# A change to a kernel

A Trainium2 kernel in Tile. Each change is traced through the code before it is run; then its result is given, and at the end why.

## The inputs

From the reference program:

~~~python
D_MODEL = 1024
BATCH = 1
SEQ = 1024
DEPTH = 1
DEC_BATCH = 8
DEC_SEQ = 8
PAST_LEN = 8192
PAGE_SIZE = 128
MIX_DIM = D_MODEL
HEAD_DIM = 64
CONV_DIM = MIX_DIM // 4
CONV_W = 3
NSA_DIM = MIX_DIM - CONV_DIM
N_Q_HEADS = NSA_DIM // HEAD_DIM
N_KV = 2
Q_PER_KV = N_Q_HEADS // N_KV
CMP_BLOCK = 32
CMP_STRIDE = 16
CMP_HID = 2 * HEAD_DIM
SEL_BLOCK = 64
CMP_PER_SEL = SEL_BLOCK // CMP_STRIDE
N_SELECT = 16
WINDOW = 512
Q_BLOCK = 128
D_FF = -(-8 * D_MODEL // (3 * 256)) * 256
ALPHA = (2 * DEPTH) ** 0.25
BETA = (8 * DEPTH) ** -0.25
EPS = 1e-5
SCALE = HEAD_DIM ** -0.5
KV_COLS = 2 * N_KV * HEAD_DIM
_C3 = 3 * CONV_DIM
SPLITS = (CONV_DIM, 2 * CONV_DIM, _C3, _C3 + NSA_DIM, _C3 + NSA_DIM + KV_COLS,
          _C3 + NSA_DIM + 2 * KV_COLS, _C3 + NSA_DIM + 3 * KV_COLS)
PROJ_DIM = _C3 + NSA_DIM + 3 * KV_COLS + 3 * N_Q_HEADS
kernel_name = 'hybrid_conv_nsa_deepnorm_adaln_step'
_first_inputs = setup_inputs
_narrow_inputs = setup_inputs
~~~

The reference program's inputs, by name, type and shape:

~~~text
x_prompt: float32 [1, 1024, 1024]
x_sample: float32 [8, 8, 1024]
cache_cmp_kv: float32 [1, 640, 128, 2, 2, 64]
cache_slc_kv: float32 [1, 640, 128, 2, 2, 64]
cache_win_kv: float32 [1, 8, 512, 2, 2, 64]
state_conv: float32 [1, 8, 2, 256]
page_table: int32 [8, 64]
c_prompt: float32 [1, 1024]
c_sample: float32 [8, 1024]
w_ada: float32 [1, 1024, 6144]
b_ada: float32 [1, 6144]
w_in: float32 [1, 1024, 2340]
conv_w: float32 [1, 3, 256]
cmp_pe: float32 [1, 2, 32, 64]
cmp_w1: float32 [1, 2, 32, 64, 128]
cmp_b1: float32 [1, 2, 128]
cmp_w2: float32 [1, 2, 128, 64]
g_conv_out: float32 [1, 256]
g_nsa_out: float32 [1, 768]
w_o: float32 [1, 1024, 1024]
ln1_g: float32 [1, 1024]
ln1_b: float32 [1, 1024]
ln2_g: float32 [1, 1024]
ln2_b: float32 [1, 1024]
w_ffn_gate: float32 [1, 1024, 2816]
w_ffn_up: float32 [1, 1024, 2816]
w_ffn_down: float32 [1, 2816, 1024]
~~~

## The kernel

This version passes the check below. Parts that the changes do not touch are left out, as marked.

~~~python
from contextlib import ExitStack
import concourse.bass as bass
import concourse.tile as tile
from concourse import mybir
from concourse.masks import make_identity
F32 = mybir.dt.float32
FR = mybir.dt.float32r
I32 = mybir.dt.int32
AF = mybir.ActivationFunctionType
ALU = mybir.AluOpType
AX = mybir.AxisListType
PSUM = bass.MemoryType.PSUM
# ... lines 13 to 17 left out
B = 8
S = 8
BS = B * S
# ... lines 21 to 37 left out
def hybrid_step(tc, I, O):
    with ExitStack() as ctx:
        K = _Step(tc, ctx, I, O)
        K.run()
class _Step:
    def __init__(self, tc, ctx, I, O):
        self.tc, self.nc, self.ctx, self.I, self.O = tc, tc.nc, ctx, I, O
    def pool(self, name, bufs, space=None, side="right"):
# ... lines 46 to 60 left out
    def mm(self, out, lhsT, rhs, start, stop):
        self.last_mm = self.nc.tensor.matmul(out, lhsT, rhs, start=start, stop=stop)
# ... lines 63 to 74 left out
    def base_pools(self):
        ctx = self.ctx
        self.const = ctx.enter_context(self.pool("const", 1, side="left"))
        self.midA, self.midB, self.midC = ExitStack(), ExitStack(), ExitStack()
        self.mida = self.midA.enter_context(self.pool("mida", 1, side="left"))
        self.midc = self.midC.enter_context(self.pool("midc", 1, side="left"))
        self.mid = self.midB.enter_context(self.pool("mid", 1, side="left"))
    def consts(self, hp, first, second):
        nc, tc, I, const = self.nc, self.tc, self.I, self.const
# ... lines 84 to 86 left out
        pt_i = self.mid.tile([64, 8], I32, name="pt_i")
        nc.sync.dma_start(pt_i[:], I["page_table"].rearrange("b (t pg) -> (b t) pg", pg=8))
# ... lines 89 to 97 left out
        nc.sync.dma_start(cn[1:9, :], I["c_sample"])
        nc.sync.dma_start(sm[34:82, 0, :], I["b_ada"].rearrange("l (c p) -> (l c) p", p=P))
        nc.sync.dma_start(sm[0:6, 1, :], I["conv_w"].rearrange("l w (c p) -> (l w c) p", p=P))
        nc.sync.dma_start(sm[6:8, 1, :], I["g_conv_out"].rearrange("l (c p) -> (l c) p", p=P))
        nc.sync.dma_start(sm[8:14, 1, :], I["g_nsa_out"].rearrange("l (c p) -> (l c) p", p=P))
        self.w2 = self.midc.tile([P, 2, HD], F32, name="w2")
        nc.sync.dma_start(self.w2[:], I["cmp_w2"][0].rearrange("e h d -> h e d"))
        part = hp.tile([64, 4, 8, 4], I32, name="hf", tag="hf")
        nc.gpsimd.iota(part[:], pattern=[[1, 4], [0, 8], [8, 4]], base=0, channel_multiplier=0)
        pt_f = hp.tile([64, 4, 8, 4], F32, name="hf", tag="hf")
        for q in range(4):
            nc.vector.scalar_tensor_tensor(pt_f[:, q], pt_i[:].unsqueeze(2).to_broadcast([64, 8, 4]), 32.0,
                                           part[:, q], op0=ALU.mult, op1=ALU.add)
        pi = bank()[:, 0:64]
        self.tr(pi, pt_f[:].rearrange("b q g c -> b (q g c)"), 64)
        self.idxc = self.mid.tile([P, 2, 64], I32, name="idxc")
        self.idx2 = self.mid.tile([P, 2, 2, 4], I32, name="idx2")
        for h in range(2):
            for par in range(2):
                nc.vector.tensor_scalar(self.idx2[:, h, par], pi[:, 4:8], 2.0, float(8 * par + h),
                                        op0=ALU.mult, op1=ALU.add)
        nc.vector.tensor_copy(self.idxc[:, 0], pi)
        idx_ready = nc.vector.tensor_scalar(self.idxc[:, 1], pi, 4.0, None, op0=ALU.add).ins
        self.sm = sm
        self.smT = const.tile([P, 96], F32, name="smT")
        nc.gpsimd.memset(self.smT[:], 0.0)
        psm = bank()[:, 0:34]
        self.tr(psm, sm[0:34, 0], 34)
        nc.vector.tensor_copy(self.smT[:, 0:34], psm)
        with tc.issue_after(idx_ready):
            second()
        self.sumM = const.tile([P, 16], F32, name="sumM")
        nc.gpsimd.tensor_tensor(self.sumM[:], self.ident[:, 0:16], self.ident[:, 32:48], op=ALU.add)
        nc.gpsimd.tensor_tensor(self.sumM[:], self.sumM[:], self.ident[:, 64:80], op=ALU.add)
        nc.gpsimd.tensor_tensor(self.sumM[:], self.sumM[:], self.ident[:, 96:112], op=ALU.add)
        psm = bank()[:, 0:96]
        self.tr(psm[:, 0:82], sm[0:82, 0], 82)
        nc.vector.tensor_copy(self.smT[:, 48:96], psm[:, 34:82])
        cs = hp.tile([9, D], F32, name="cs", tag="t4", bufs=3)
        nc.scalar.activation(cs[:], cn[:], AF.Silu)
        pc = bank()[:, 0:128].rearrange("p (k c) -> p k c", k=KD)
        for k in range(KD):
            self.tr(pc[:, k, 0:9], cs[:, k * P:(k + 1) * P], 9)
        self.cT = self.mid.tile([P, KD, 32], F32, name="cT")
        nc.vector.memset(self.cT[:], 0.0)
        nc.vector.tensor_copy(self.cT[:, :, 0:9], pc[:, :, 0:9])
        self.eps = const.tile([P, 1], F32, name="eps")
        nc.vector.memset(self.eps[:], EPS)
        self.row_maps(hp)
    def load_w1(self, dst, s, e, eng):
        for q in range(4):
            src = self.I["cmp_w1"][0, e, 16 * s + 4 * q:16 * s + 4 * q + 4]
            eng.dma_start(dst[32 * q:32 * q + 32, e], src.rearrange("j (u i) h -> i (j u) h", u=2))
    def hidden_bias(self, wt, wb, hp, bank):
        nc = self.nc
        self.cbias = self.const.tile([P, 2], F32, name="cbias")
        pa = bank()
        for e in range(2):
            for q in range(16):
                c, r = 16 * e + q, 32 * (q % 4)
                self.mm(pa[r:r + 32, P * e:P * e + P], self.smT[:, c:c + 32],
                        (wt, wb)[q // 8][:, e, q % 8], q < 4, q >= 12)
        ev = hp.tile([P, 256], F32, name="aev", tag="aev")
        nc.scalar.copy(ev[:], pa[:, 0:256])
        pb = bank()
# ... lines 163 to 175 stand in the diff
        nc.vector.scalar_tensor_tensor(pt_f[:], pt_i[:].unsqueeze(2).to_broadcast([32, 16, 8]), 8.0, part[:],
                                       op0=ALU.mult, op1=ALU.add)
        pi = bank()[:, 0:32]
        self.tr(pi, pt_f[:].rearrange("b g c -> b (g c)"), 32)
        self.idx = self.mid.tile([P, 32], I32, name="idx")
        nc.vector.tensor_copy(self.idx[:], pi)
    def row_maps(self, hp):
        nc, tc, const = self.nc, self.tc, self.mid
        self.selw = const.tile([P, 240], FR, name="selw")
        self.imp = const.tile([P, CH + 4], F32, name="imp")
        self.trow = const.tile([P, 2], F32, name="trow")
        ti = hp.tile([P, 3, 242], I32, name="rowi", tag="t4", bufs=3)
        tt = hp.tile([P, 4, 242], F32, name="rowf", tag="t4", bufs=3)
        io, x, t = (ti[:, k] for k in range(3))
        xf, tf, gf, iof = (tt[:, k] for k in range(4))
        sc = hp.tile([P, 4], F32, name="st", tag="st")
        nc.gpsimd.iota(io[:, 0:240], pattern=[[1, 240]], base=0, channel_multiplier=0)
        nc.gpsimd.iota(io[:, 240:241], pattern=[[0, 1]], base=0, channel_multiplier=1)
        nc.gpsimd.iota(io[:, 241:242], pattern=[[0, 1]], base=0, channel_multiplier=1)
        nc.vector.tensor_scalar(x[:], io[:], 63, None, op0=ALU.bitwise_and)
        nc.vector.tensor_copy(xf[:], x[:])
        nc.vector.tensor_scalar(t[:], xf[:], 43.0, None, op0=ALU.mult)
        nc.vector.tensor_scalar(t[:], t[:], 8, None, op0=ALU.arith_shift_right)
        nc.vector.tensor_copy(tf[:], t[:])
        nc.vector.tensor_copy(iof[:], io[:])
        nc.vector.tensor_scalar(t[:], io[:], 6, None, op0=ALU.arith_shift_right)
        nc.vector.tensor_copy(gf[:], t[:])
        nc.vector.tensor_copy(self.trow[:], tf[:, 240:242])
        nc.vector.scalar_tensor_tensor(gf[:], gf[:], 8.0, tf[:], op0=ALU.mult, op1=ALU.add)
        nc.vector.tensor_scalar(xf[:], xf[:], 48.0, -1000.0, op0=ALU.is_ge, op1=ALU.mult)
        nc.vector.tensor_tensor(gf[:], gf[:], xf[:], op=ALU.add)
        nc.vector.tensor_scalar(sc[:, 0:1], gf[:, 240:241], 112.0, None, op0=ALU.add)
        nc.vector.tensor_scalar(self.selw[:], iof[:, 0:240], sc[:, 0:1], None, op0=ALU.is_equal)
    def sel(self, b):
        return self.selw[:, 112 - 16 * b:240 - 16 * b]
    def phase_cmp(self):
        nc, tc, I, O = self.nc, self.tc, self.I, self.O
        const = self.const
        mid = self.mid
        self.hs2 = self.midc.tile([P, KD, 2 * BS], FR, name="hs2")
        self.knT = mid.tile([P, 2, 2, BS], FR, name="knT")
        self.vn = mid.tile([BS, 2, P], F32, name="vn")
        self.gs = mid.tile([BS, 36], F32, name="gs")
        self.modT = const.tile([P, 4, KD, 16], F32, name="modT")
        self.gev = self.mida.tile([P, 2, D], F32, name="gev")
        self.Qh = mid.tile([P, B, P], FR, name="Qh")
        self.Ql = mid.tile([P, B, P], FR, name="Ql")
        self.oc = mid.tile([P, B, HD], F32, name="oc")
        cache = I["cache_cmp_kv"].rearrange("l n (c j) e g d -> (l n c) (j e g d)", c=32)
        half_rows = I["cache_cmp_kv"].rearrange("l n (c j) e g d -> (l n c) (j e g d)", c=64)
        with ExitStack() as cx:
            pool = lambda n, b, **k: cx.enter_context(self.pool(n, b, **k))
            hp = self.hpx.enter_context(self.pool("ch", 2))
            wp = pool("cw", 1)
            tp = pool("ct", 4)
            acx = cx.enter_context(ExitStack())
            ap = acx.enter_context(self.pool("ca", 5))
            psA = pool("psA", 4, space=PSUM)
            psM, bank = self.psM, self.bank
            units = [(b, a) for b in range(B) for a in (1, 0)]
            X = {}
            def gather(n, k):
                b, a = units[n]
                if k == 0:
                    X[n] = self.ring[:, 8 * (n % 2):8 * (n % 2) + 8]
# ... lines 241 to 259 left out
                nc.vector.tensor_tensor(ws[w], wt[w], wb[w], op=ALU.add)
            def first_rows():
                for h in range(2):
                    for k in range(8):
                        gather_half(h, k)
                prep_w(0)
            self.consts(hp, load_w, first_rows)
            imp = self.imp
            nc.gpsimd.memset(self.f32(self.Qh[:]), 0.0)
            nc.gpsimd.memset(self.f32(self.Ql[:]), 0.0)
            nc.gpsimd.memset(imp[:], 0.0)
            later = []
            def tick():
                for i, (n, f) in enumerate(later):
                    later[i] = (n - 1, f)
                for n, f in [e for e in later if e[0] <= 0]:
                    later.remove((n, f))
                    f()
            PARTS = (0, 1, 2, 3, 4, 5)
            tiles = {}
            loads = [("a", s, h) for s in range(8) for h in range(2)]
            loads += [("q", s, h) for s in range(3) for h in range(2)]
            loads += [("a", s, h) for s in range(8, 24) for h in range(2)]
            loads += [("q", s, h) for s in range(3, 6) for h in range(2)]
            qcols = lambda s: (768 + 256 * s, 292 if s == 5 else 256)
            def load_next():
                if not loads:
                    return
                kind, s, h = loads.pop(0)
                t = tiles[kind, s, h] = ap.tile([P, 4, 292], F32, name="wa", tag="wa")
                src, c, n = (I["w_ada"][0], 256 * s, 256) if kind == "a" else (I["w_in"][0], *qcols(s))
                nc.sync.dma_start(t[:, :, 0:n], src[512 * h:512 * h + 512, c:c + n].rearrange("(k p) c -> p k c", p=P))
            def ada(s):
                pa = bank()
                for h in range(2):
                    w = tiles.pop(("a", s, h))
                    for q in range(4):
                        self.mm(pa[32 * q:32 * q + 32, 0:256], self.cT[:, 4 * h + q, :], w[:, q, 0:256], h == 0, h == 1)
                    load_next()
                part, off = divmod(256 * s, D)
                if part in (2, 5):
                    g = self.gev[:, part // 3, off:off + 256]
                    nc.scalar.copy(g, pa[:, 0:256])
                    t = hp.tile([P, 256], F32, name="bad", tag="aev")
                    nc.sync.dma_start(t[0:9, :], I["b_ada"][:, 256 * s:256 * s + 256].to_broadcast([9, 256]))
                    nc.gpsimd.tensor_tensor(g[0:9, :], g[0:9, :], t[0:9, :], op=ALU.add)
                    return
                ev = hp.tile([P, 256], F32, name="aev", tag="aev")
                nc.scalar.copy(ev[:], pa[:, 0:256])
                def fin():
                    pt = bank()
                    slot = {0: 0, 1: 1, 3: 2, 4: 3}[part]
                    for c in range(2):
                        self.mm(pt[:, 16 * c:16 * c + 16], ev[:, P * c:P * c + P], self.sumM[:], True, True)
                    for c in range(2):
                        kk = off // P + c
                        nc.vector.tensor_scalar(self.modT[:, slot, kk, :], pt[:, 16 * c:16 * c + 16],
                                                self.smT[:, 48 + 8 * part + kk:49 + 8 * part + kk],
                                                1.0 if part in (1, 4) else 0.0, op0=ALU.add, op1=ALU.add)
                later.append((1, fin))
            now = [0]
            PH = 2
            def adas(slices):
                for s in slices:
                    ada(s)
                    if s % 2 == 0:
                        continue
                    yield
                    while now[0] % 8 != PH:
                        yield
            wqs = {}
            def w_split(s, c):
                n = qcols(s)[1]
                w = tiles["q", s, c // 2]
                wq = wqs[s, c] = hp.tile([P, 2, 2, 292], FR, name="wq", tag="t4", bufs=3)
                self.split(wq[:, 0, :, 0:n], wq[:, 1, :, 0:n], w[:, 2 * (c % 2):2 * (c % 2) + 2, 0:n])
                if c % 2:
                    tiles.pop(("q", s, c // 2))
                    load_next()
            def project(s, evac):
                n = qcols(s)[1]
                pq = None
                for c in range(4):
                    if (s, c) not in wqs:
                        w_split(s, c)
                    yield
                    if s not in (2, 5) or c < 3:
                        w_split(*divmod(4 * s + c + 1, 4))
                    if pq is None:
                        pq = bank()
                    wq = wqs.pop((s, c))
                    for q in range(2):
                        k = 2 * c + q
                        self.mm2(pq[:, 0:n], self.hs2[:, k, :], wq[:, 0, q, 0:n], wq[:, 1, q, 0:n], k == 0, k == KD - 1)
                evac(pq)
            def sample_kv():
                win_s = O[8].rearrange("l b t e g d -> (l b) t (e g d)")
                out = [O[n].rearrange("l b t e g d -> (l b t) (e g d)") for n in (6, 7)]
                def evac(s):
                    def f(pq):
                        n = qcols(3 + s)[1]
                        st = hp.tile([P, 292], F32, name="kvn", tag="kvn", bufs=1)
                        self.both_parts(st[0:BS, 0:n], pq[:, 0:n])
                        if s < 2:
                            nc.sync.dma_start(out[s], st[0:BS, 0:KV])
                        else:
                            nc.scalar.activation(self.gs[:], st[0:BS, 256:292], AF.Sigmoid)
                            for b in range(B):
                                nc.sync.dma_start(win_s[b, 504:512, :], st[8 * b:8 * b + 8, 0:KV])
                        if s:
                            nc.vector.tensor_copy(self.vn[:, s - 1, :], st[0:BS, 128:256])
                            pt = bank()
                            self.tr(pt[:, 0:BS], st[0:BS, 0:128], BS)
                            self.split(self.knT[:, s - 1, 0, :], self.knT[:, s - 1, 1, :], pt[:, 0:BS])
                    return f
                for s in range(3):
                    yield from project(3 + s, evac(s))
            def sample_q():
                xs = hp.tile([BS, D], F32, name="xs", tag="t4", bufs=3)
                nc.sync.dma_start(xs[:], I["x_sample"].rearrange("b t d -> (b t) d"))
                yield from adas(range(8))
                px = bank()
                pxv = px[:].rearrange("p (k b t) -> p k b t", k=KD, b=B)
                for k in range(KD):
                    self.tr(px[:, BS * k:BS * k + BS], xs[:, P * k:P * k + P], BS)
                yield
                hs = hp.tile([P, KD, B, S], F32, name="hs", tag="t2")
                mod = lambda i: self.modT[:, i, :, 1:9].unsqueeze(3).to_broadcast([P, KD, B, S])
                nc.vector.tensor_tensor(hs[:], pxv, mod(1), op=ALU.mult)
                nc.vector.tensor_tensor(hs[:], hs[:], mod(0), op=ALU.add)
                hsf = hs[:].rearrange("p k b t -> p k (b t)")
                self.split(self.hs2[:, :, 0:BS], self.hs2[:, :, BS:P], hsf)
                qn = hp.tile([BS, NH * HD], F32, name="qn", tag="t4", bufs=3)
                for s in range(3):
                    yield from project(s, lambda pq, s=s: self.both_parts(qn[:, 256 * s:256 * s + 256], pq[:, 0:256]))
                yield
                pt = bank()
                for m in range(6):
                    self.tr(pt[:, BS * m:BS * m + BS], qn[:, P * m:P * m + P], BS)
                yield
                for g in range(G):
                    for par in range(2):
                        src = pt[64 * par:64 * par + 64, 192 * g:192 * g + 192].rearrange(
                            "p (m b t) -> p m b t", m=3, b=B)
                        view = lambda q: q[64 * g:64 * g + 64, :, 64 * g:64 * g + 48].rearrange(
                            "p b (t m r) -> p r m b t", t=S, m=3)[:, par]
                        nc.scalar.copy(view(self.Qh), src)
                        nc.vector.tensor_tensor(view(self.Ql), src, self.f32(view(self.Qh)), op=ALU.subtract)
                yield
                self.q_ready = True
                yield from adas(range(8, 24))
                for _ in range(6):
                    yield
                yield
                yield
                yield from sample_kv()
                acx.close()
                swin = self.swin = self.swinx.enter_context(self.pool("swin", 1, side="left"))
                self.M = swin.tile([P, B, 6], F32, name="sM")
                self.L = swin.tile([P, B, 6], F32, name="sL")
                self.OSw = swin.tile([P, B, 2, HD], F32, name="sOw")
                self.sample_masks(swin, hp)
                for b in range(B):
                    yield from win_attn(b)
                self.bias = swin.tile([P, B, P], F32, name="bias", tag="Xw")
                while len(done) < B - 1:
                    yield
                yield from self.top_blocks(range(B - 1), hp, bank)
                while len(done) < B:
                    yield
                yield from self.top_blocks(range(B - 1, B), hp, bank)
            def win_attn(b):
# ... lines 432 to 438 stand in the diff
                    self.tr(pt[:, P * j:P * j + P], X[:, j, 0:P], P)
                k = hp.tile([P, 2, CH], FR, name="Kw", tag="t4", bufs=3)
                self.split(k[:, 0], k[:, 1], pt[:])
                yield
                yield
                ps, pn = bank(), bank()
                self.mm3(ps[:], self.Qh[:, b, :], self.Ql[:, b, :], k[:, 0], k[:, 1], True, True)
                kn = self.knT[:].rearrange("p e u c -> p (e u c)")
                self.mm(pn[:, 0:256], self.Qh[:, b, :], kn, True, False)
                self.mm(pn[:, 0:256], self.Ql[:, b, :], kn, False, True)
                E = hp.tile([P, 640], F32, name="Ew", tag="t4", bufs=3)
                st = self.swin.tile([P, 4], F32, name="wst", tag="wst", bufs=2)
                new = self.mnew[:, 56 - 8 * b:120 - 8 * b]
                def reduce_max(o, n, a, mask, init, acc):
                    nc.vector.tensor_tensor_reduce(out=E[:, o:o + n], in0=a, in1=mask, scale=1.0, scalar=init,
                                                   op0=ALU.add, op1=ALU.max, accum_out=acc)
                reduce_max(0, CH, ps[:], self.mwin[:], -3e38, st[:, 0:1])
                pv = pn[:, 0:256].rearrange("p (e u c) -> p e u c", e=2, u=2)
                nc.scalar.copy(E[:, CH:640].rearrange("p (e c) -> p e c", e=2), pv[:, ::-1, 1])
                for e in range(2):
                    o = 576 - 64 * e
                    nc.vector.tensor_tensor(E[:, o:o + 64], pv[:, e, 0], E[:, o:o + 64], op=ALU.add)
                reduce_max(CH, 64, E[:, CH:576], new, st[:, 0:1], M[:, b, 5:6])
                reduce_max(576, 64, E[:, 576:640], new, -3e38, M[:, b, 4:5])
                nc.vector.tensor_scalar(st[:, 1:3], M[:, b, 4:6], -SCALE, None, op0=ALU.mult)
# ... lines 464 to 469 stand in the diff
                pt, pq = bank(), bank()
                for j in range(4):
                    self.tr(pt[:, P * j:P * j + P], E[:, P * j:P * j + P], P)
                for j in range(2):
                    self.tr(pq[0:64, P * j:P * j + P], E[:, CH + 64 * j:CH + 64 * j + 64], P)
                t = self.swin.tile([P, CH], F32, name="Etw", tag="Etw")
                nc.scalar.copy(t[:], pt[:])
                t2 = hp.tile([P, 256], F32, name="Etn", tag="aev")
                nc.vector.tensor_copy(t2[0:64], pq[0:64, 0:256])
                yield
                yield
                po = bank()
                for j in range(4):
                    self.values(po, t[:, P * j:P * j + P], X[:, j, P:2 * P], j == 0, False)
                self.values(po, t2[0:64, 0:P], self.vn[:, 1, :], False, True)
                self.values(po[:, P:], t2[0:64, P:2 * P], self.vn[:, 0, :], True, True)
                for e in range(2):
                    nc.vector.tensor_copy(self.OSw[:, b, e, :], po[:, P * (1 - e):P * (1 - e) + HD])
                yield
            done = []
            Kc, Vc, ready = {}, {}, []
            self.q_ready = False
            def cmp_attn():
                for b in range(B):
                    while not (self.q_ready and b in ready):
                        yield
                    yield
                    kc, vc = Kc.pop(b), Vc.pop(b)
                    ps = bank()
                    self.mm3(ps[:], self.Qh[:, b, :], self.Ql[:, b, :], kc[:, 0, :], kc[:, 1, :], True, True)
                    st = hp.tile([P, 4], F32, name="st", tag="st")
                    nc.vector.tensor_reduce(st[:, 0:1], ps[:, 0:CH - 1], axis=AX.X, op=ALU.max)
                    nc.vector.tensor_scalar(st[:, 1:2], st[:, 0:1], -SCALE, None, op0=ALU.mult)
                    E = hp.tile([P, CH], F32, name="E", tag="t2")
                    nc.gpsimd.memset(E[:, CH - 1:CH], 0.0)
                    nc.scalar.activation(E[:, 0:CH - 1], ps[:, 0:CH - 1], AF.Exp, bias=st[:, 1:2], scale=SCALE,
                                         accum_out=st[:, 2:3])
                    nc.vector.reciprocal(st[:, 3:4], st[:, 2:3])
# ... lines 508 to 515 stand in the diff
                    pT = hp.tile([P, CH], F32, name="pT", tag="t2")
                    nc.scalar.copy(pT[:], pt[:])
                    yield
                    yield
                    po = bank()
                    for q in range(4):
                        self.values(po, pT[:, P * q:P * q + P], vc[:, q], q == 0, q == 3)
                    pi = bank()
                    for u in range(2):
                        self.mm(pi[:], self.sel(b), pn[:, u, :], u == 0, u == 1)
                    nc.vector.tensor_copy(self.oc[:, b, :], po[:, 0:HD])
                    nc.vector.tensor_tensor(imp[:, 0:CH], imp[:, 0:CH], pi[:], op=ALU.add)
                    done.append(b)
                    yield
            steps = [(0, e, 2 * h + j) for h in range(2) for e in range(2) for j in range(2)]
            steps += [(n, e, j) for n in range(1, len(units)) for e in range(2) for j in range(4)]
            xt, sums, acc, carry = {}, {}, {}, {}
            def blocks(k):
                n, e, j = steps[k]
                x = xt[k] = tp.tile([P, 2, 512], F32, name="XT", tag="XT")
                o = 256 * j + 128 * e
                nc.vector.transpose(out=x[:].rearrange("p u (t c) -> p (u t) c", t=4), in_=X[n][:, :, o:o + 128])
                t = sums[k] = tp.tile([P, 512], F32, name="XS", tag="XS")
                (nc.gpsimd if n else nc.vector).tensor_tensor(t[:], x[:, 0], x[:, 1], op=ALU.add)
                if n + 1 < len(units):
                    q = k - 8 * n
                    if q < 4:
                        gather(n + 1, 2 * q)
                        gather(n + 1, 2 * q + 1)
            def view(a, u):
                return a.rearrange("p (t g u r) -> p u g t r", t=4, g=G, u=2)[:, u]
            def back(i):
                k, u = divmod(i, 2)
                n, e, j = steps[k]
                b, a = units[n]
                first, last = j == 0 and u == 0, j == 3 and u == 1
                if first:
                    acc[n, e] = [psA.tile([P, 512], F32, name="psA", tag="psA") for _ in range(2)]
                o, os = acc[n, e]
                w = slice(None), e, 2 * j + u
                self.mm(o[:, 0:HALF], wt[w], view(xt[k][:, 1], u), first, False)
                self.mm(o[:, HALF:], wb[w], view(xt[k][:, 0], u), False, last)
                self.mm(os[:, 0:HALF], ws[w], view(sums[k][:], u), first, last)
                if not last:
                    return
                if a == 1 and e == 0:
                    carry[b] = hp.tile([P, 2, G, 1], F32, name="carry", tag="carry")
                bx = hp.tile([P, G, 129], F32, name="bx", tag="bx")
                nc.scalar.copy(bx[:, :, 0:128], o[:, HALF:].rearrange("p (g i) -> p g i", g=G))
                if a == 1:
                    nc.gpsimd.memset(bx[:, :, 128:129], 0.0)
                    nc.gpsimd.tensor_copy(carry[b][:, e], bx[:, :, 0:1])
                else:
                    nc.gpsimd.tensor_copy(bx[:, :, 128:129], carry[b][:, e])
                hf = hp.tile([P, G, HALF], F32, name="hh", tag="hh")
                t = hp.tile([P, G, 128], F32, name="tb", tag="aev")
                ty = o[:, 0:HALF].rearrange("p (g i) -> p g i", g=G)
                nc.vector.tensor_tensor(t[:], ty, bx[:, :, 0:128], op=ALU.add)
                nc.vector.tensor_tensor(hf[:, :, 1::2], ty, bx[:, :, 1:129], op=ALU.add)
                nc.vector.tensor_tensor(hf[:, :, 0::2], os[:, 0:HALF].rearrange("p (g i) -> p g i", g=G), t[:],
                                        op=ALU.subtract)
                nc.scalar.activation(hf[:], hf[:], AF.Gelu_apprx_tanh, bias=self.cbias[:, e:e + 1])
                later.append((4, lambda: second(b, a, e, hf)))
            def second(b, a, e, h):
                if b not in Kc and b not in ready:
                    Kc[b] = hp.tile([P, 2, CH], FR, name="Kc", tag="Kc", bufs=1)
                    Vc[b] = hp.tile([P, 4, P], F32, name="Vc", tag="Vc", bufs=1)
                po = bank()
                for g in range(G):
                    self.mm(po[64 * g:64 * g + 64, 0:HALF], self.w2[:, e, :], h[:, g, :], True, True)
                if e == 0:
                    s = slice(HALF * a, HALF * a + HALF)
                    self.split(Kc[b][:, 0, s], Kc[b][:, 1, s], po[:, 0:HALF])
                else:
                    vt = hp.tile([P, HALF], F32, name="vt", tag="vt", bufs=1)
                    nc.scalar.copy(vt[:], po[:, 0:HALF])
                    def fin():
                        pv = bank()
                        for q in range(2):
                            self.tr(pv[:, P * q:P * q + P], vt[:, P * q:P * q + P], P)
                        s = slice(2 * a, 2 * a + 2)
                        nc.scalar.copy(Vc[b][:, s, :], pv[:, 0:HALF].rearrange("p (q c) -> p q c", q=2))
                        if a == 0:
                            ready.append(b)
                    later.append((2, fin))
            for _ in range(5):
                load_next()
            threads = [sample_q(), cmp_attn()]
            def background():
                for th in list(threads):
                    try:
                        next(th)
# ... lines 608 to 614 stand in the diff
                k = i // 2
                if i % 2 == 0 and k + 2 < len(steps):
                    blocks(k + 2)
                back(i)
                now[0] = i
                if i == W1:
                    with tc.issue_after(self.last_mm.ins):
                        prep_w(1)
# ... lines 623 to 633 stand in the diff
                        self.fetch_slc()
            assert not tiles and not loads
        def rest():
            while later or threads:
                tick()
                background()
                yield
        return rest()
    def values(self, out, e, v, start, stop):
        for g in range(G):
            r = slice(64 * g, 64 * g + 64)
            self.mm(out[r, 0:HD], e[:, r], v[:, r], start, stop)
    def top_blocks(self, batches, hp, bank):
        nc, imp = self.nc, self.imp
        t = hp.tile([P, 3, 136], F32, name="top", tag="t4", bufs=3)
        sc, r1, r2 = (t[:, k, 0:130] for k in range(3))
        m8 = hp.tile([P, 16], F32, name="m8", tag="m8", bufs=1)
        nc.vector.memset(sc, 3e38)
        nc.vector.tensor_reduce(sc[:, 1:127], imp[:, 4:508].rearrange("p (n c) -> p n c", c=4), axis=AX.X, op=ALU.add)
        nc.vector.tensor_tensor(sc[:, 1:127], sc[:, 1:127],
                                imp[:, 0:504].rearrange("p (n c) -> p n c", c=4)[:, :, 3], op=ALU.add)
        n = 129
        nc.vector.max(out=m8[:, 0:8], in_=sc[:, 0:n])
        nc.vector.match_replace(out=r1[:, 0:n], in_to_replace=m8[:, 0:8], in_values=sc[:, 0:n], imm_value=-1.0)
        nc.vector.max(out=m8[:, 8:16], in_=r1[:, 0:n])
        nc.vector.match_replace(out=r2[:, 0:n], in_to_replace=m8[:, 8:16], in_values=r1[:, 0:n], imm_value=-1.0)
        pick = hp.tile([P, 3, P], FR, name="pick", tag="t4", bufs=3)
        nc.vector.tensor_scalar(pick[:, 0], r2[:, 0:128], -0.5, None, op0=ALU.is_lt)
        yield
        yield
        for b in batches:
            pt = bank()
            self.tr(pt[:, 0:128], self.f32(self.sel(b)), P)
            spread = pick[:, 1 + b % 2]
            nc.scalar.copy(spread, pt[:, 0:128])
            yield
            pb = bank()
            self.mm(pb[:, 0:128], spread, pick[:, 0], True, True)
            nc.vector.tensor_scalar(self.bias[:, b, :], pb[:, 0:128], -1.0, -NEG, op0=ALU.add, op1=ALU.mult)
            yield
    W_CHUNKS = ((0, 256), (512, 256), (256, 256), (1536, 256), (768, 256), (1024, 256), (1280, 256),
                (1792, 256), (2048, 292))
    def phase_proj(self):
        nc, tc, I, O = self.nc, self.tc, self.I, self.O
        smT = self.smT
        self.latep = ExitStack()
        self.stg = self.latep.enter_context(self.pool("stg", 2, side="left"))
        self.late2 = self.latep.enter_context(self.pool("late2", 1, side="left"))
        self.gates = self.late2.tile([P, NT, 36], F32, name="gates")
        self.Vpc = self.late2.tile([64, P], F32, name="Vpc")
        self.kpc = self.late2.tile([P, G, 2, 64], FR, name="kpc")
        self.qop = self.cq.enter_context(self.pool("qo", NT + 2))
        self.cat = {NT: self.qop.tile([P, D], F32, name="qo", tag="qo")}
        with ExitStack() as cx:
            pool = lambda n, b, **k: cx.enter_context(self.pool(n, b, **k))
            half = lambda n: pool("hT" + n, 1).tile([P, KD, 512], FR, name="hT" + n)
            hTh, hTl = [None, half("h1")], [None, None]
            hTh[0], hTl[0] = half("h0"), half("l0")
            xp = pool("x0", 1)
            x0 = xp.tile([P, 4, D], F32, name="x0", tag="x0")
            wr, hpool, wp = pool("wr", 4), pool("hin", 2), pool("wsp", 6)
            psA, psX = pool("psPA", 4, space=PSUM), pool("psPX", 4, space=PSUM)
            bank = lambda: psX.tile([P, 512], F32, name="psX", tag="psX")
            raws, W = {}, {}
            nload = [0]
            def load():
# ... lines 700 to 706 left out
                with tc.issue_after(self.last_x.ins):
# ... lines 708 to 732 left out
            for _ in range(4):
# ... lines 734 to 759 left out
            def out_T2(c, blk, extra):
                a = [psA.tile([P, 512], F32, name="psPA", tag="psPA") for _ in range(2)]
# ... lines 762 to 792 left out
            conv = ExitStack()
            cp = None
            for c in range(3):
                for n, (ct, blk) in enumerate(order):
# ... lines 797 to 803 left out
                    if c == 0 and n == 1:
# ... lines 805 to 810 left out
                        use = cp.tile([P, 2, B, S + 2], F32, name="use")
                        ysT = cp.tile([P, 2, B, S], F32, name="ysT")
                        scv = cp.tile([16, CONV], F32, name="scv")
                        ylast = cp.tile([P, 2, B, 2], F32, name="ylast")
# ... lines 815 to 845 left out
                else:
# ... lines 847 to 849 left out
                    with tc.issue_after(self.last_load.ins):
# ... lines 851 to 853 left out
                if c == 1:
                    def sample_conv():
                        for _ in range(4):
# ... lines 857 to 861 left out
                        for ct in range(2):
                            nc.scalar.copy(use[:, ct, :, 2:S + 2], pt[:, 64 * ct:64 * ct + 64].rearrange("p (b t) -> p b t", b=B))
                            nc.scalar.copy(use[:, ct, :, 0:2],
                                           pt[:, 128 + 16 * ct:144 + 16 * ct].rearrange("p (b t) -> p b t", b=B))
# ... lines 866 to 871 left out
                        for _ in range(5):
# ... lines 873 to 911 left out
            while side:
                background()
            conv.close()
            with self.pool("pcmp", 1) as cp:
# ... lines 916 to 924 left out
                while side:
                    background()
            self.kvp = ExitStack()
# ... lines 928 to 946 left out
            for br in range(2):
                c = 7 + br
                for i in range(NT):
# ... lines 950 to 957 left out
                    self.last_kd = nc.vector.tensor_copy(kd[:], a[:, 0:P].rearrange("p (g d) -> p g d", g=G).unsqueeze(2)
                                                         .to_broadcast([P, G, 2, HD])).ins
# ... lines 960 to 991 left out
    def prompt_compress(self, bank, cp):
        nc, I, O = self.nc, self.I, self.O
# ... lines 994 to 1003 left out
        for e in range(2):
            x = cp.tile([P, 8, G, 64], F32, name="xpT", tag="xpT")
            for g in range(G):
                xr = cp.tile([64, 16, HD], F32, name="xpr", tag="xpr", bufs=2)
                nc.sync.dma_start(xr[:], src[:, :, e, g, :])
                for _ in range(7):
# ... lines 1010 to 1045 left out
    def phase_prompt(self):
        nc, tc = self.nc, self.tc
        with ExitStack() as cx:
# ... lines 1049 to 1191 left out
            def both(a, b):
# ... lines 1193 to 1207 left out
                while n < len(t) or any(k >= n for k in at):
                    if n < len(t):
                        steps.append((0.33, t[n]))
                    steps += at.get(n, [])
                    n += 1
                return steps, [eb, ob]
            def window(sc, va, tail):
# ... lines 1215 to 1233 left out
                for _, f in sorted(ev, key=lambda e: e[0]):
                    f()
            FRONT, LEAD, BURST = 0.6, 2.0, 2
            with tc.issue_after(self.last_kd):
# ... lines 1238 to 1255 left out
    def sample_masks(self, mp, hp):
# ... lines 1257 to 1259 left out
        io = hp.tile([P, CH], I32, name="mio", tag="t2")
# ... lines 1261 to 1270 left out
    def fetch_slc(self):
        if self.nslc == 4 * B:
# ... lines 1273 to 1279 left out
    def phase_sample(self, rest):
        nc, tc, I = self.nc, self.tc, self.I
        with ExitStack() as cx:
# ... lines 1283 to 1285 left out
            OS = rp.tile([P, B, 4, HD], F32, name="sO")
            grow = rp.tile([P, B, 3], F32, name="grow")
# ... lines 1288 to 1295 left out
            for g in range(G):
                nc.sync.dma_start(grow[64 * g:64 * g + 48, :, :],
                                  gz[g].rearrange("(b t) r c -> (t r) b c", b=B))
# ... lines 1299 to 1301 left out
            units = [(b, q) for b in range(B) for q in range(4)]
# ... lines 1303 to 1307 left out
            osum = self.swin.tile([P, B, HD], F32, name="osum", tag="mwin")
# ... lines 1309 to 1342 left out
                        ps = psS.tile([P, 512], F32, name="psM", tag="psM")
# ... lines 1344 to 1428 left out
            def write_out():
                for g in range(G):
                    nc.sync.dma_start(oz[g].rearrange("(b t) r d -> (t r) b d", b=B), osum[64 * g:64 * g + 48])
# ... lines 1432 to 1477 left out
    def phase_mix(self):
        nc, tc, I = self.nc, self.tc, self.I
        self.glp = ExitStack()
# ... lines 1481 to 1485 left out
        for u in range(2):
            nc.vector.tensor_copy(self.selS[:, BS * u:BS * u + BS].rearrange("p (b t) -> p b t", b=B),
                                  self.sumM[:, 1:9].unsqueeze(2).to_broadcast([P, B, S]))
# ... lines 1489 to 1491 left out
        with ExitStack() as cx:
# ... lines 1493 to 1497 left out
            for k in range(KD):
                r = wr.tile([P, D], F32, name="wor", tag="wor")
                wload = nc.sync.dma_start(r[:], I["w_o"][0, P * k:P * k + P, :]).ins
# ... lines 1501 to 1514 left out
            def sums(i):
# ... lines 1516 to 1526 left out
                with tc.issue_after(wload):
# ... lines 1528 to 1545 left out
            def proj(i):
                m, t = rows(i), mT.pop(i)
                ps = [psA.tile([P, 512], F32, name="psWA", tag="psWA") for _ in range(2)]
# ... lines 1549 to 1562 left out
            for n in ("g", "b"):
                gl[n] = glp.tile([P, D], F32, name="ln1" + n)
                with tc.issue_after(wload):
# ... lines 1566 to 1585 left out
    def build_h2(self, b, k, bank, hf):
# ... lines 1587 to 1596 left out
        if b == 2:
            v = lambda a: a[:, 256:320].rearrange("p (b t) -> p b t", b=B)
            mod = lambda s: self.modT[:, s, k, 1:9].unsqueeze(2).to_broadcast([P, B, S])
# ... lines 1600 to 1604 left out
    def phase_ffn(self):
        nc, tc, I, O = self.nc, self.tc, self.I, self.O
        gl = self.gl2
        with ExitStack() as cx:
# ... lines 1609 to 1652 left out
            def gate(m, w, blocks=(0, 1, 2)):
                pg = {b: psG.tile([P, 512], F32, name="psFG", tag="psFG") for b in blocks}
                product(pg, w, blocks)
                if m not in S:
                    S[m] = lp.tile([P, TA], F32, name="sl", tag="sl")
                for b in blocks:
                    c0, n = BLOCKS[b]
                    nc.scalar.activation(S[m][:, c0:c0 + n], pg[b][:, 0:n], AF.Silu)
# ... lines 1661 to 1722 left out
            def done(n=1):
                used[0] += n
                while npd[0] < min(used[0] + 5, len(seq)):
                    prep()
            for _ in range(2):
                load()
            done(0)
            for n, (a, b) in enumerate(self.GROUPS):
                for m in range(a, b):
# ... lines 1732 to 1747 left out
                    if m == a and n:
                        p, q = self.GROUPS[n - 1]
                        while npd[0] < used[0] + q - p:
# ... lines 1751 to 1758 left out
            while npd[0] < len(seq):
                prep()
            ln2 = [rp.tile([P, D], F32, name="fr", tag="fr") for _ in range(2)]
# ... lines 1762 to 1779 left out
    def merge(self, a, b):
        n = max(len(a), len(b), 1)
        i = j = 0
        for k in range(n):
            while i < len(a) and i * n <= k * len(a):
                a[i]()
                i += 1
            while j < len(b) and j * n <= k * len(b):
                b[j]()
                j += 1
    def copy_win(self):
        win_in = self.I["cache_win_kv"].rearrange("l b t e g d -> (l b) t (e g d)")
        win_s = self.O[8].rearrange("l b t e g d -> (l b) t (e g d)")
        with self.tc.issue_after(self.last_lo.ins):
            self.nc.gpsimd.dma_start(win_s[:, 0:504, :], win_in[:, 8:512, :])
    def run(self):
        tc, ctx = self.tc, self.ctx
        self.base_pools()
        self.cq = ExitStack()
        self.xs, self.nslc = {}, 0
        with ExitStack() as bs:
            self.ring = bs.enter_context(self.pool("cx", 1)).tile([P, 16, 1024], F32, name="X", tag="X")
            self.psM = bs.enter_context(self.pool("psM", 3, space=PSUM))
            self.bank = lambda: self.psM.tile([P, 512], F32, name="psM", tag="psM")
            self.hpx, self.swinx = ExitStack(), ExitStack()
# ... lines 1805 to 1817 left out
_INS = ["x_prompt", "x_sample", "cache_cmp_kv", "cache_slc_kv", "cache_win_kv", "state_conv", "page_table",
        "c_prompt", "c_sample", "w_ada", "b_ada", "w_in", "conv_w", "cmp_pe", "cmp_w1", "cmp_b1", "cmp_w2",
        "g_conv_out", "g_nsa_out", "w_o", "ln1_g", "ln1_b", "ln2_g", "ln2_b", "w_ffn_gate", "w_ffn_up", "w_ffn_down"]
_OUTS = [(1, T, D), (B, S, D), (1, 1, T, 2, G, HD), (1, 1, T, 2, G, HD), (1, 1, 512, 2, G, HD), (1, 1, 2, CONV),
         (1, B, S, 2, G, HD), (1, B, S, 2, G, HD), (1, B, 512, 2, G, HD), (1, B, 2, CONV)]
def kernel(**inputs):
# ... lines 1824 to 1828 left out
    arrays, ins, outs = {}, {}, []
    for name in _INS:
        a = _np.ascontiguousarray(inputs[name])
        arrays[f"in_{name}_dram"] = a
        ins[name] = nc.dram_tensor(f"in_{name}_dram", a.shape, mybir.dt.from_np(a.dtype), kind="ExternalInput").ap()
    for i, shape in enumerate(_OUTS):
        outs.append(nc.dram_tensor(f"out_{i}_dram", shape, F32, kind="ExternalOutput").ap())
    with _tile.TileContext(nc) as tc:
        hybrid_step(tc, ins, outs)
    r = _run(nc, [arrays], core_ids=[0])
    return tuple(r.results[0][f"out_{i}_dram"] for i in range(len(_OUTS)))
~~~

## The check

Each version is built for the chip and then run in the instruction-level simulator with its race detector on. The run must end, and the outputs must be finite and agree with the reference within bounds. A version can fail by a data race, a semaphore race, a deadlock, NaN or inf, wrong values, a read of memory that it has not written, or a refusal by the build. The simulator fills memory that was never written with NaN and refuses most reads of bytes that still belong to an earlier tile. Tile gives a tile its slot at its first write; tiles of one tag take their slots in the order in which the code first writes them, while other ready work may be reordered; a deadlock over slots is found when the kernel is built.

## Change 1, to the kernel above

~~~diff
--- before.py
+++ after.py
@@ -163,13 +163,15 @@
         for e in range(2):
             self.mm(pb[:, e:e + 1], ev[:, P * e:P * e + P], self.sumM[:, 0:1], True, True)
         nc.vector.tensor_tensor(self.cbias[:], pb[:, 0:2], self.smT[:, 32:34], op=ALU.add)
+    def load_pages(self):
+        self.pt_s = self.mid.tile([32, 16], I32, name="pt_s")
+        self.nc.sync.dma_start(self.pt_s[:], self.I["page_table"].rearrange("b (q pg) -> (b q) pg", pg=16))
     def cmp_weights(self, hp, bank):
         nc, I = self.nc, self.I
         psm = bank()[:, 0:14]
         self.tr(psm, self.sm[0:14, 1], 14)
         nc.vector.tensor_copy(self.smT[:, 34:48], psm)
-        pt_i = self.mid.tile([32, 16], I32, name="pt_s")
-        nc.sync.dma_start(pt_i[:], I["page_table"].rearrange("b (q pg) -> (b q) pg", pg=16))
+        pt_i = self.pt_s
         part = hp.tile([32, 16, 8], I32, name="hf", tag="hf")
         nc.gpsimd.iota(part[:], pattern=[[0, 16], [1, 8]], base=0, channel_multiplier=0)
         pt_f = hp.tile([32, 16, 8], F32, name="hf", tag="hf")
@@ -432,7 +434,7 @@
                 M, L = self.M, self.L
                 X = self.swin.tile([P, 4, KV], F32, name="Xw", tag="Xw")
                 nc.sync.dma_start(X[:], I["cache_win_kv"][0, b].rearrange("(p a) e g d -> p a (e g d)", a=4))
-                for _ in range(5):
+                for _ in range(4):
                     yield
                 pt = bank()
                 for j in range(4):
@@ -464,6 +466,7 @@
                 for c0, c1, slot in ((0, 576, 5), (576, 640, 4)):
                     nc.scalar.activation(E[:, c0:c1], E[:, c0:c1], AF.Exp, bias=st[:, slot - 3:slot - 2], scale=SCALE,
                                          accum_out=L[:, b, slot:slot + 1])
+                yield
                 yield
                 yield
                 yield
@@ -508,8 +511,8 @@
                     nc.vector.tensor_scalar(E[:], E[:], st[:, 3:4], None, op0=ALU.mult)
                     pn = hp.tile([P, 2, CH], FR, name="pn", tag="t4", bufs=3)
                     self.split(pn[:, 0], pn[:, 1], E[:], "pool", "pool")
-                    yield
-                    yield
+                    for _ in range(2 if b == B - 1 else 4):
+                        yield
                     pt = bank()
                     for q in range(4):
                         self.tr(pt[:, P * q:P * q + P], E[:, P * q:P * q + P], P)
@@ -608,7 +611,7 @@
                     except StopIteration:
                         threads.remove(th)
             NM = 2 * len(steps)
-            W1, HB, BG = 0, 5, 7
+            W1, HB, CW, BG = 0, 5, 14, 13
             blocks(0)
             blocks(1)
             for i in range(NM):
@@ -623,11 +626,12 @@
                 if i == HB:
                     with tc.issue_after(self.last_mm.ins):
                         self.hidden_bias(wt, wb, hp, bank)
-                if i == HB + 1:
+                    self.load_pages()
+                if i == CW:
                     self.cmp_weights(hp, bank)
                 tick()
                 if i >= BG:
-                    with tc.issue_after(self.last_mm.ins) if i == BG else ExitStack():
+                    with ExitStack():
                         background()
                 if i in (NM - 14, NM - 4):
                     for _ in range(2):
~~~

### Trace

1. The diff, hunk by hunk.
 - `load_pages` is new. It makes the mid tile `pt_s` [32,16] I32 and issues its page-table DMA; `cmp_weights` now takes `pt_i = self.pt_s`.
 - `win_attn`: the yields after the `Xw` load go from 5 to 4, and those after the Exp go from 3 to 4.
 - `cmp_attn`: the yields after the split into `pn` (tag t4) go from 2 to 4, except for the last batch. The lifetimes of `E`, `pn` and `Vc` are touched.
 - Constants: BG goes from 7 to 13, and `cmp_weights` moves from i = 6 to CW = 14.
 - At i = 5 `load_pages` is called; `issue_after` around the first `background()` is removed. This shifts everything in the threads, hence the psM banks and the tags t4, aev, Kc and Vc.

2. `pt_s`: does a write precede the read under that name? `self.load_pages()` runs at i = 5, and `cmp_weights` reads `self.pt_s` at i = 14. The only writer is the DMA, which covers all of [32,16]. The first printed caller that could need `self.idx` is `fetch_slc` at i = 242. `hidden_bias` at i = 5 reads smT columns 0:34 and the adas read 48:96, so the later write of columns 34:48 is not read early in the printed lines. The slot of `sm` is in lines left out.

3. `win_attn`: the total is 5+2+3+2+1 = 13 yields before and 4+2+4+2+1 = 13 after. `Kw` is still dead when `Ew` is first written, and `Ew` lives 4 rounds. This closes with t4's three slots.

4. `pn` now lives 6 rounds. Do t4's three slots suffice where it meets `sample_kv`? At a project round the live tiles are the previous `wq`, the new `wq` and `pn`, which makes three. `mm2` of the previous `wq` precedes the next `w_split` but one, so each first write has a slot freed by earlier code. Closed.

5. The removed `issue_after` only freed the first adas from an ordering edge. Tile still tracks their data, and psM first writes remain in code order. No race follows.

6. The thread shift, by hand. `adas` resumes only at `now[0] % 8 == 2`.
 - Old: pairs at i = 7, 10, 18, 26; px at 34; project 35 to 47; `pt` at 48; Q at 49; `q_ready` at 50. `cmp_attn(0)` yields at 50 and reads `Kc[0]` at 51.
 - New: pairs at 13, 18, 26, 34; px at 42; project starts at 43 and evacuates at 47, 51 and 55; `pt` of the qn transposes at 56; Q at 57; `q_ready` at 58. `cmp_attn(0)` reads `Kc[0]` at 59.
 - A six-step change in BG therefore moves the first read of `Kc[0]` by eight steps.

7. Does something wait on `Kc[0]` before 59? `Kc[b] = hp.tile(..., tag="Kc", bufs=1)` has one slot, and likewise `Vc`. The `Kc[1]` writes are in `second`.
 - Unit n = 2 is (b=1, a=1), i = 32 to 47. Its e = 0 sums end at i = 39. `later.append((4, ...))` is ticked at 39, 40, 41 and 42, so `second(1,1,0)` runs at 42.
 - It takes `po = bank()`, writes it by matmul, then `self.split(Kc[b][:, 0, s], ...)` from po. The split is the first write of `Kc[1]` and needs the slot of `Kc[0]`, whose last reader is the `mm3` at 59. So po(42) stays held until that mm3.

8. The e = 1 side: its sums end at 47, so `second(1,1,1)` runs at 50. Its po is copied into `vt` and freed. `fin` runs at 52: `pv = bank()`, two transposes, then `nc.scalar.copy(Vc[b][:, s, :], ...)`, the first write of `Vc[1]`. That waits for `Vc[0]`, read by `self.values(po, ...)` in `cmp_attn(0)` at 59+4+2 = 65. So pv(52) stays held too.

9. The third bank. Unit n = 3 is (b=1, a=0), i = 48 to 63; its e = 0 ends at 55, so `second(1,0,0)` runs at 58, in `tick()` and thus before that round's `background()`. It takes po(58) and its split writes the other half of the same `Kc[1]`, which still has no slot. So po(58) is held as well.

10. Do banks reach po(58) at all? psM has 3 bufs.
 - With po(42) held, project's pq and the po of round 50 fit, the latter freed by the copy to `vt`.
 - With pv(52) held, the pq of slice 2 (52 to 55) takes the third bank and is freed by its evacuation.
 - `pt` at 56 is freed by the Q copies at 57.
 - Then po(58) takes the third bank. All three are now held.

11. What would release them? The `mm3` of `cmp_attn(0)` at 59 needs its own `ps = bank()`. In code order ada(8) and ada(9) at round 58 also ask for banks before it, each with `pa = bank()`. The first writes of tag psM go in code order, and no slot is free. `ps` cannot be written before a bank returns. po(42) and po(58) return only after `Kc[0]` is released by that mm3; pv(52) returns only after `Vc[0]` is released by `values`, which comes later still. The cycle is closed, and reordering of other work does not open it.

12. Cross-check against the passing code: there the mm3 on `Kc[0]` is at 51, before pv(52) and before po(58). At 51 only po(42) is stuck, so `ps` has a bank; `Vc[0]` is read at 51+2+2 = 55, before 58. The count agrees with that version being able to build.

13. Later rounds: from b = 1 on, `Kc[b]` is read at 32b+37 and the next is written from 32b+42; `Vc[b]` is read at 32b+43 and the next is written at 32b+52. Those close. The loads are consumed by about i = 142, so `assert not tiles and not loads` holds in this count.

14. Weighing: the page load, the yields and the t4 tag close. The cycle among three psM banks and the single Kc and Vc slots follows from tag order alone and holds on every schedule. The forecast is a deadlock over slots, met when the kernel is built.

Verdict before the run: it deadlocks (chance of passing: 5 in 100).

### Result

The version deadlocked.

~~~text
DeadlockException: Deadlock detected!
Tile Kc_874 (needed by I-879, InstTensorCopy from kernel.py::54) is waiting for a slot of tag 'Kc' (without tag= or offset=, a tile's tag is its name) of pool 'ch' (bufs=1); all of that tag's slots are held by Kc_491.
Tile Vc_875 (needed by I-1063, InstTensorCopy from kernel.py::600) is waiting for a slot of tag 'Vc' (without tag= or offset=, a tile's tag is its name) of pool 'ch' (bufs=1); all of that tag's slots are held by Vc_492.
Tile wa_1162 (needed by I-1163, InstDMACopy from kernel.py::293) is waiting for a slot of tag 'wa' (without tag= or offset=, a tile's tag is its name) of pool 'ca' (bufs=5); all of that tag's slots are held by wa_1035, wa_1067, wa_1094, wa_951, wa_997.
Tile psM_1157 (needed by I-1158, InstMatmult from kernel.py::62) is waiting for a slot of tag 'psM' (without tag= or offset=, a tile's tag is its name) of pool 'psM' (bufs=3); all of that tag's slots are held by psM_1060, psM_1152, psM_876.
Tile tb_1245 (needed by I-1246, InstTensorTensor from kernel.py::576) is waiting for a slot of tag 'aev' of pool 'ch' (bufs=2); all of that tag's slots are held by bad_1171, bad_1188.
Tile bx_1516 (needed by I-1518, InstMemset from kernel.py::569) is waiting for a slot of tag 'bx' (without tag= or offset=, a tile's tag is its name) of pool 'ch' (bufs=2); all of that tag's slots are held by bx_1241, bx_1384.
Tile psA_1398 (needed by I-1400, InstMatmult from kernel.py::62) is waiting for a slot of tag 'psA' (without tag= or offset=, a tile's tag is its name) of pool 'psA' (bufs=4); all of that tag's slots are held by psA_1122, psA_1123, psA_1267, psA_1268.
Tile XT_1484 (needed by I-1485, InstStreamTranspose from kernel.py::540) is waiting for a slot of tag 'XT' (without tag= or offset=, a tile's tag is its name) of pool 'ct' (bufs=4); all of that tag's slots are held by XT_1344, XT_1373, XT_1394, XT_1413.
[cut]
~~~

## Trying a fix

Steps 7 to 11 found it. Kc_874 and Vc_875 wait on Kc_491 and Vc_492; psM_876, psM_1060 and psM_1152 are po(42), pv(52) and po(58); psM_1157 is the next request, at round 58, queued ahead of the freeing mm3's ps. The trigger is BG = 13; the message is cut.

~~~diff
--- before.py
+++ after.py
@@ -612,5 +612,5 @@
                         threads.remove(th)
             NM = 2 * len(steps)
-            W1, HB, CW, BG = 0, 5, 14, 13
+            W1, HB, CW, BG = 0, 5, 14, 9
             blocks(0)
             blocks(1)
~~~

BG = 9 is the latest start that catches the slot at 10: pairs at 9, 10, 18 and 26, q_ready at 50. The mm3 at 51 frees Kc[0] and po(42). With four yields, values come at 57, before po(58), while only pv(52) is held beside po and pi. The early page load, CW = 14 and all yields stay. The risk is bank or t4 pressure in rounds counted through left-out helpers, which looks small. Chance of passing: 88 in 100.

The patched version passed the check.

The run, in the simulator and not on a chip, confirms that `BG = 9` alone clears the bank cycle; the yields, `CW = 14`, the early page load and the removed `issue_after` pass with it. It does not show by a run that 9 is the latest start that works; that rests on the count. The patch removes the cycle itself and gives up four of the six steps by which the change delayed the start of the background work. By the count, of the pairs only the first still comes later than before the change, at 9 and not at 7: the second pair is at 10 and `q_ready` at 50 in both.

## Why change 1 failed

The deciding rule is given with the check: tiles of one tag are first written in the order of the code, so a request for a psM bank cannot be passed by a later one, even by the one whose matmul would free the others. Before the change, `BG = 7` with the `% 8` gate put the first reads of `Kc[0]` and `Vc[0]` at 51 and 55, ahead of the `po` of 58.

On a chip. The build stops while the instructions are being ordered, so no program exists and nothing reaches a chip.

The trace in hindsight. The forecast was right, and by the real cause; steps 7 to 11 decided it.

Step 2 is false: "reads smT columns 0:34". `self.smT[:, c:c + 32]` with c from 0 to 31 reads columns 0 to 62, which includes 34:48. Those columns are thus read before their later write, but without harm: the memset of `smT` fills them, and `self.sumM[:, 0:1]` sums only rows 0, 32, 64 and 96.

Recounts of 59, 65, 51, 55, 242 and 142 hold. The deadlock settles the bank cycle but does not test the yield and t4 closings of steps 3 and 4. The patched version keeps those yields and passes, though with the threads started at 9, not at 13. Step 2 left the slot of `sm` to left-out lines.

To carry over. When a start constant of interleaved generators moves, recount through any modulo gate the round of the last read of each `bufs=1` tile, then count how many shared PSUM banks wait on that slot before the freeing matmul takes its own bank.
